# Small per-head normalisation arithmetic (reciprocal square root, head norms, differential-attention output norm) shared between the vector engine and GpSimd

A Trainium2 kernel in Tile, reviewed for correctness before it was run.

## The reference

~~~python
import math
import jax, jax.numpy as jnp
from jax import lax
import numpy as np
D_MODEL = 1024
BATCH = 1
SEQ = 1024
DEPTH = 2
N_EVEN = (DEPTH + 1) // 2
N_ODD = DEPTH // 2
QBLK = 128
EPS = 1e-6
MASK_VALUE = -1e30
A_WIDTH = D_MODEL // 2
A_HEAD_DIM = 64
A_HEADS = A_WIDTH // (2 * A_HEAD_DIM)
B_WIDTH = D_MODEL - A_WIDTH
POOL_WINDOWS = (2, 4, 8, 16)
B_GROUPS = len(POOL_WINDOWS)
B_GROUP_DIM = B_WIDTH // B_GROUPS
AB_IN = 3 * A_WIDTH + B_WIDTH
C_HEAD_DIM = 64
C_Q_HEADS = D_MODEL // C_HEAD_DIM
C_KV_HEADS = 2
C_GROUP = C_Q_HEADS // C_KV_HEADS
C_WINDOW = 128
C_IN = (C_Q_HEADS + 2 * C_KV_HEADS) * C_HEAD_DIM
D_FF = 2816
CONV_W = 3
kernel_name = "hybrid_diffattn_pool_swa_sink_convffn"
def rms_norm(x, g):
    xf = x.astype(jnp.float32)
    y = xf * lax.rsqrt(jnp.mean(xf * xf, axis=-1, keepdims=True) + EPS)
    return (y * g.astype(jnp.float32)).astype(x.dtype)
def alibi_slopes(n):
    return 2.0 ** (-8.0 * jnp.arange(1, n + 1, dtype=jnp.float32) / n)
def diff_attention(q, k, v, lam, lam_init, sub_g):
    B, S = q.shape[0], q.shape[1]
    nb = S // QBLK
    scale = A_HEAD_DIM ** -0.5
    slopes = alibi_slopes(A_HEADS)
    kf = k.astype(jnp.float32)
    vf = v.astype(jnp.float32)
    key_pos = jnp.arange(S)
    qb = q.reshape(B, nb, QBLK, A_HEADS, 2, A_HEAD_DIM).transpose(1, 0, 2, 3, 4, 5)
    def block(args):
        qi, i = args
        qpos = i * QBLK + jnp.arange(QBLK)
        rel = (qpos[:, None] - key_pos[None, :]).astype(jnp.float32)
        bias = jnp.where(rel[None] >= 0, -slopes[:, None, None] * rel[None], MASK_VALUE)
        s = jnp.einsum('bqhmd,bkhmd->bhmqk', qi.astype(jnp.float32), kf) * scale + bias[None, :, None]
        p = jax.nn.softmax(s, axis=-1)
        attn = p[:, :, 0] - lam * p[:, :, 1]
        return jnp.einsum('bhqk,bkhe->bqhe', attn, vf)
    o = lax.map(block, (qb, jnp.arange(nb)))
    o = o.transpose(1, 0, 2, 3, 4).reshape(B, S, A_HEADS, 2 * A_HEAD_DIM)
    o = rms_norm(o, sub_g) * (1.0 - lam_init)
    return o.reshape(B, S, A_WIDTH)
def pool_mixer(u, w_group, scale):
    B, S = u.shape[0], u.shape[1]
    uf = u.astype(jnp.float32)
    cs = jnp.pad(lax.cumsum(uf, axis=1), ((0, 0), (1, 0), (0, 0)))
    pos = jnp.arange(S)
    outs = []
    for g, w in enumerate(POOL_WINDOWS):
        lo_c, hi_c = g * B_GROUP_DIM, (g + 1) * B_GROUP_DIM
        csg = cs[:, :, lo_c:hi_c]
        start = jnp.maximum(pos + 1 - w, 0)
        win_sum = csg[:, 1:] - csg[:, start]
        cnt = jnp.minimum(pos + 1, w).astype(jnp.float32)
        outs.append(win_sum / cnt[None, :, None] - uf[:, :, lo_c:hi_c])
    pooled = jnp.stack(outs, axis=2)
    mixed = jnp.einsum('bsgc,gcd->bsgd', pooled, w_group.astype(jnp.float32))
    return mixed.reshape(B, S, B_WIDTH) * scale.astype(jnp.float32)
def sliding_window_attention(q, k, v, sinks):
    B, S = q.shape[0], q.shape[1]
    nb = S // QBLK
    scale = C_HEAD_DIM ** -0.5
    slopes = alibi_slopes(C_Q_HEADS).reshape(C_KV_HEADS, C_GROUP)
    sink = sinks.astype(jnp.float32).reshape(C_KV_HEADS, C_GROUP)[None, :, :, None, None]
    pad = ((0, 0), (QBLK, 0), (0, 0), (0, 0))
    kp = jnp.pad(k.astype(jnp.float32), pad)
    vp = jnp.pad(v.astype(jnp.float32), pad)
    qb = q.reshape(B, nb, QBLK, C_KV_HEADS, C_GROUP, C_HEAD_DIM).transpose(1, 0, 2, 3, 4, 5)
    a_idx = jnp.arange(QBLK)[:, None]
    j_idx = jnp.arange(2 * QBLK)[None, :]
    rel = QBLK + a_idx - j_idx
    alibi = -slopes[:, :, None, None] * rel.astype(jnp.float32)
    def block(args):
        qi, i = args
        kb = lax.dynamic_slice_in_dim(kp, i * QBLK, 2 * QBLK, axis=1)
        vb = lax.dynamic_slice_in_dim(vp, i * QBLK, 2 * QBLK, axis=1)
        key_pos = (i - 1) * QBLK + j_idx
        valid = (rel >= 0) & (rel < C_WINDOW) & (key_pos >= 0)
        bias = jnp.where(valid, alibi, MASK_VALUE)
        s = jnp.einsum('bqhgd,bkhd->bhgqk', qi.astype(jnp.float32), kb) * scale + bias
        m = jnp.maximum(jnp.max(s, axis=-1, keepdims=True), sink)
        p = jnp.exp(s - m)
        denom = jnp.sum(p, axis=-1, keepdims=True) + jnp.exp(sink - m)
        return jnp.einsum('bhgqk,bkhd->bqhgd', p / denom, vb)
    o = lax.map(block, (qb, jnp.arange(nb)))
    return o.transpose(1, 0, 2, 3, 4, 5).reshape(B, S, C_Q_HEADS * C_HEAD_DIM)
def diff_pool_layer(x, layer_idx, norm_g, w_in, q_g, k_g, lam_p, sub_g, w_group, pool_scale, w_out):
    B, S = x.shape[0], x.shape[1]
    proj = rms_norm(x, norm_g) @ w_in
    q, k, v, u = jnp.split(proj, [A_WIDTH, 2 * A_WIDTH, 3 * A_WIDTH], axis=-1)
    q = rms_norm(q.reshape(B, S, A_HEADS, 2, A_HEAD_DIM), q_g)
    k = rms_norm(k.reshape(B, S, A_HEADS, 2, A_HEAD_DIM), k_g)
    v = v.reshape(B, S, A_HEADS, 2 * A_HEAD_DIM)
    lam_init = 0.8 - 0.6 * math.exp(-0.3 * layer_idx)
    lp = lam_p.astype(jnp.float32)
    lam = jnp.exp(jnp.sum(lp[0] * lp[1])) - jnp.exp(jnp.sum(lp[2] * lp[3])) + lam_init
    a_out = diff_attention(q, k, v, lam, lam_init, sub_g)
    b_out = pool_mixer(u, w_group, pool_scale)
    mix = jnp.concatenate([a_out.astype(jnp.float32), b_out], axis=-1).astype(x.dtype)
    return x + mix @ w_out
def swa_layer(x, norm_g, w_in, q_g, k_g, sinks, w_out):
    B, S = x.shape[0], x.shape[1]
    proj = rms_norm(x, norm_g) @ w_in
    kv_w = C_KV_HEADS * C_HEAD_DIM
    q, k, v = jnp.split(proj, [C_Q_HEADS * C_HEAD_DIM, C_Q_HEADS * C_HEAD_DIM + kv_w], axis=-1)
    q = rms_norm(q.reshape(B, S, C_KV_HEADS, C_GROUP, C_HEAD_DIM), q_g)
    k = rms_norm(k.reshape(B, S, C_KV_HEADS, C_HEAD_DIM), k_g)
    v = v.reshape(B, S, C_KV_HEADS, C_HEAD_DIM)
    o = sliding_window_attention(q, k, v, sinks).astype(x.dtype)
    return x + o @ w_out
def conv_glu_ffn(x, norm_g, w_up, conv_w, conv_b, w_down):
    S = x.shape[1]
    h = rms_norm(x, norm_g) @ w_up
    hp = jnp.pad(h, ((0, 0), (CONV_W - 1, 0), (0, 0)))
    c = conv_b
    for j in range(CONV_W):
        c = c + conv_w[j] * hp[:, j:j + S]
    gate, up = jnp.split(c, 2, axis=-1)
    return x + (jax.nn.silu(gate) * up) @ w_down
def setup_inputs(seed: int = 0) -> dict:
    key = jax.random.key(seed)
    ks = jax.random.split(key, 24)
    f32 = jnp.float32
    nrm = lambda k, shape, s: jax.random.normal(k, shape, f32) * s
    return {
        "x": nrm(ks[0], (BATCH, SEQ, D_MODEL), 1.0),
        "ab_norm": 1.0 + nrm(ks[1], (N_EVEN, D_MODEL), 0.02),
        "ab_w_in": nrm(ks[2], (N_EVEN, D_MODEL, AB_IN), D_MODEL ** -0.5),
        "a_q_norm": 1.0 + nrm(ks[3], (N_EVEN, A_HEAD_DIM), 0.02),
        "a_k_norm": 1.0 + nrm(ks[4], (N_EVEN, A_HEAD_DIM), 0.02),
        "a_lambda": nrm(ks[5], (N_EVEN, 4, A_HEAD_DIM), 0.1),
        "a_sub_norm": 1.0 + nrm(ks[6], (N_EVEN, 2 * A_HEAD_DIM), 0.02),
        "b_w_group": nrm(ks[7], (N_EVEN, B_GROUPS, B_GROUP_DIM, B_GROUP_DIM), B_GROUP_DIM ** -0.5),
        "b_scale": 1.0 + nrm(ks[8], (N_EVEN, B_WIDTH), 0.1),
        "ab_w_out": nrm(ks[9], (N_EVEN, A_WIDTH + B_WIDTH, D_MODEL), (A_WIDTH + B_WIDTH) ** -0.5),
        "c_norm": 1.0 + nrm(ks[10], (N_ODD, D_MODEL), 0.02),
        "c_w_in": nrm(ks[11], (N_ODD, D_MODEL, C_IN), D_MODEL ** -0.5),
        "c_q_norm": 1.0 + nrm(ks[12], (N_ODD, C_HEAD_DIM), 0.02),
        "c_k_norm": 1.0 + nrm(ks[13], (N_ODD, C_HEAD_DIM), 0.02),
        "c_sinks": nrm(ks[14], (N_ODD, C_Q_HEADS), 0.5),
        "c_w_out": nrm(ks[15], (N_ODD, C_Q_HEADS * C_HEAD_DIM, D_MODEL), (C_Q_HEADS * C_HEAD_DIM) ** -0.5),
        "f_norm": 1.0 + nrm(ks[16], (DEPTH, D_MODEL), 0.02),
        "f_w_up": nrm(ks[17], (DEPTH, D_MODEL, 2 * D_FF), D_MODEL ** -0.5),
        "f_conv": nrm(ks[18], (DEPTH, CONV_W, 2 * D_FF), CONV_W ** -0.5),
        "f_conv_b": nrm(ks[19], (DEPTH, 2 * D_FF), 0.02),
        "f_w_down": nrm(ks[20], (DEPTH, D_FF, D_MODEL), D_FF ** -0.5),
    }
def reference(x, ab_norm, ab_w_in, a_q_norm, a_k_norm, a_lambda, a_sub_norm, b_w_group, b_scale,
              ab_w_out, c_norm, c_w_in, c_q_norm, c_k_norm, c_sinks, c_w_out,
              f_norm, f_w_up, f_conv, f_conv_b, f_w_down):
    for layer in range(DEPTH):
        if layer % 2 == 0:
            e = layer // 2
            x = diff_pool_layer(x, layer, ab_norm[e], ab_w_in[e], a_q_norm[e], a_k_norm[e],
                                a_lambda[e], a_sub_norm[e], b_w_group[e], b_scale[e], ab_w_out[e])
        else:
            o = layer // 2
            x = swa_layer(x, c_norm[o], c_w_in[o], c_q_norm[o], c_k_norm[o], c_sinks[o], c_w_out[o])
        x = conv_glu_ffn(x, f_norm[layer], f_w_up[layer], f_conv[layer], f_conv_b[layer], f_w_down[layer])
    return x
_drawn_inputs = setup_inputs
def setup_inputs(seed=0):
    import zlib
    import numpy as np
    out = dict(_drawn_inputs(seed))
    spreads = {}
    factors = {'a_q_norm': 5.07,
     'a_k_norm': 6.421,
     'a_sub_norm': 5.006,
     'c_norm': 8.0,
     'c_q_norm': 8.0,
     'c_k_norm': 8.0,
     'f_norm': 3.395,
     'f_conv_b': 3.419,
     'c_sinks': 64.0}
    for name, (base, spread) in spreads.items():
        noise = np.random.default_rng([zlib.crc32(name.encode()), seed]).standard_normal(out[name].shape)
        drawn = base * np.exp(spread * noise) if base else spread * noise
        out[name] = __import__('jax').numpy.asarray(drawn.astype(out[name].dtype))
    for name, factor in factors.items():
        out[name] = (out[name] * factor).astype(out[name].dtype)
    return out
~~~

## The kernel before

This version passed the check below.

Parts that the change does not touch are left out, as marked.

~~~python
import math
from contextlib import ExitStack
from itertools import islice
import numpy as np
import concourse.bacc as _bacc
import concourse.bass as bass
import concourse.tile as tile
from concourse import mybir
from concourse.bass_utils import run_bass_kernel_spmd as _run
from concourse._compat import with_exitstack
F32 = mybir.dt.float32
F32R = mybir.dt.float32r
I32 = mybir.dt.int32
AF = mybir.ActivationFunctionType
ALU = mybir.AluOpType
AX = mybir.AxisListType
P = 128
D = 1024
S = 1024
ND = D // P
NB = S // P
HALF = 512
NF = 22
EPS = 1e-6
BIG = 1e30
AH = 4
LAM_INIT = 0.8 - 0.6 * math.exp(-0.3 * 0)
WINDOWS = (2, 4, 8, 16)
NG = 4
RATES_A = (0.75, 0.75, 0.7, 1.5)
RATES_C = (0.6, 0.6, 0.6, 1.5)
SPLIT_A = 20
SPLIT_C = 2
RATE_OUT = 1.3
TAIL0 = 1
SLOT = 2 * P + 1
PRE_C = 6
PRE_G = (0, 0, 1, 0)
O_DVE = 0
CLAIM2 = 1
CLAIM = 1
TAIL1 = 6
UPB = 'qd'
CH = 1
X0 = 2
SQ = 2
W0 = 1
W1 = 1
ACC_DVE = ()
LO_IN = 0
LO_UP = 0
LO_OUT = 0
PAR_NORM = 0
PAR_AQ, PAR_AK, PAR_SUB, PAR_CQ, PAR_CK = 32, 33, 34, 35, 36
PAR_BS = 37
PAR_SINK = 41
PAR_N = 57
class Trunk:
    def __init__(self, ctx, tc, I, out):
        self.tc, self.nc, self.I, self.out = tc, tc.nc, I, out
        mk = lambda name, bufs, **k: ctx.enter_context(tc.tile_pool(name=name, bufs=bufs, **k))
        self.pc = mk("const", 1)
        self.pt = mk("small", 4)
        self.pa = mk("acts", 1)
        self.ps = mk("psum", 1, space=bass.MemoryType.PSUM)
# ... lines 66 to 69 left out
    BUFS = {"x": 8, "xg": 16, "rbc": 1, "wr": 2, "ws": 8}
    MIX_A = {"t": 5, "g": 9}
    MIX_C = {"t": 4, "g": 10}
    UP = {"snap": 4, "T": 12}
    DOWN = {"gr": 4, "g": 8}
    def enter(self, bufs):
        self.leave()
        self.n += 1
        self.scope = self.tc.tile_pool(name=f"scope_{self.n}", bufs=1, reuse_waits="tile")
        self.pr, self.bufs = self.scope.__enter__(), bufs
    def leave(self):
        if self.scope is not None:
            self.scope.__exit__(None, None, None)
            self.scope = None
    def big(self, tag, dt=F32, shape=(P, 1024)):
        self.n += 1
        pool, bufs = (self.pa, self.BUFS) if tag in self.BUFS else (self.pr, self.bufs)
        return pool.tile(list(shape), dt, name=f"{tag}_{self.n}", tag=tag, bufs=bufs[tag])
    def half(self, dt=F32, shape=(P, 512)):
        self.n += 1
        return self.pa.tile(list(shape), dt, name=f"hf_{self.n}", tag="hf", bufs=4)
    def small(self, cols, tag, dt=F32, bufs=2):
        self.n += 1
        return self.pt.tile([P, cols], dt, name=f"{tag}_{self.n}", tag=tag, bufs=bufs)
    BANKS = {"s": 3, "q": 3, "d": 2}
    def bank(self, tag="q"):
        self.n += 1
        return self.ps.tile([P, 512], F32, name=f"ps{tag}_{self.n}", tag="ps" + tag, bufs=self.BANKS[tag])
    def mm3(self, out, pairs):
        k = 0
        n = 3 * len(pairs)
        for (ah, al), (bh, bl) in pairs:
            for a, b in ((ah, bh), (ah, bl), (al, bh)):
                self.nc.tensor.matmul(out, a, b, start=(k == 0), stop=(k == n - 1))
                k += 1
    def urgent(self, offset=4000):
        return self.tc.high_priority(offset=offset)
    def split(self, raw, hi, lo, eng=None):
        nc = self.nc
        nc.scalar.activation(hi, raw, AF.Copy)
        (eng or nc.vector).tensor_tensor(out=lo, in0=raw, in1=hi.bitcast(F32), op=ALU.subtract)
    def weave(self, main, side, rate):
        credit = 0.0
        for cost in main:
            credit += cost * rate
            while credit > 0:
                step = next(side, None)
                if step is None:
                    break
                credit -= step
    @staticmethod
    def drain(gen):
        for _ in gen:
            pass
    def load_split(self, src, tag="ws", shape=(P, 1024), eng=None, stage="wr"):
        nc = self.nc
        raw = self.big(stage, F32, shape)
        nc.sync.dma_start(raw[:], src)
        hi = self.big(tag, F32R, shape)
        lo = self.big(tag, F32R, shape)
        with self.urgent():
            self.split(raw[:], hi[:], lo[:], eng or nc.gpsimd)
        return hi, lo
    def rsqrt(self, out, z, cols):
        nc = self.nc
        seed = self.small(cols, "seed", I32, bufs=1)
        nc.vector.tensor_scalar(seed[:], z.bitcast(I32), -0.5, float(0x5F3759DF), ALU.mult, ALU.add)
        zh = self.small(cols, "zh", bufs=1)
        nc.vector.tensor_scalar(zh[:], z, -0.5, None, ALU.mult)
        y = seed[:].bitcast(F32)
        for it in range(3):
            t = self.small(cols, "nt", bufs=1)
            nc.vector.tensor_tensor(out=t[:], in0=y, in1=y, op=ALU.mult)
            nc.vector.tensor_tensor(out=t[:], in0=t[:], in1=zh[:], op=ALU.mult)
            if it < 2:
                yn = self.small(cols, "ny")
                dst = yn[:]
            else:
                dst = out
            nc.vector.scalar_tensor_tensor(
                out=dst, in0=t[:], scalar=1.5, in1=y, op0=ALU.add, op1=ALU.mult)
            y = dst
    def setup(self):
        nc, I = self.nc, self.I
        c = lambda name, cols, dt=F32: self.pc.tile([P, cols], dt, name=name, tag=name)
        self.cnt = c("cnt", 16)
        nc.sync.dma_start(self.cnt[:], I["counts"])
        nc.vector.reciprocal(self.cnt[:], self.cnt[:])
        self.gq = c("gq", 2)
        nc.vector.tensor_scalar(self.gq[:, 0:1], self.par[:, PAR_AQ:PAR_AQ + 1], -0.125, None, ALU.mult)
        nc.vector.tensor_scalar(self.gq[:, 1:2], self.par[:, PAR_CQ:PAR_CQ + 1], -0.125, None, ALU.mult)
        self.subg = c("subg", 1)
        nc.vector.tensor_scalar(
            self.subg[:], self.par[:, PAR_SUB:PAR_SUB + 1], 1.0 - LAM_INIT, None, ALU.mult)
        self.nsink = c("nsink", 16)
        nc.vector.tensor_scalar(
            self.nsink[:], self.par[:, PAR_SINK:PAR_SINK + 16], -1.0, None, ALU.mult)
    def setup_lambda(self):
        nc, I = self.nc, self.I
        c = lambda name, cols: self.pc.tile([P, cols], F32, name=name, tag=name)
        lam = self.half()
        nc.sync.dma_start(lam[:, :256], I["lam"])
        lp = lam[:, :256].rearrange("p (a b d) -> p a b d", a=2, b=2)
        pv = lam[:, 256:384].rearrange("p (a d) -> p a d", a=2)
        nc.vector.tensor_tensor(out=pv, in0=lp[:, :, 0, :], in1=lp[:, :, 1, :], op=ALU.mult)
        ls = c("lamsum", 2)
        nc.vector.tensor_reduce(ls[:], pv, axis=AX.X, op=ALU.add)
        le = c("lamexp", 2)
        nc.scalar.activation(le[:], ls[:], AF.Exp)
        self.neglam = c("neglam", 1)
        nc.vector.scalar_tensor_tensor(
            out=self.neglam[:], in0=le[:, 1:2], scalar=LAM_INIT, in1=le[:, 0:1],
            op0=ALU.subtract, op1=ALU.subtract)
    def norm_begin(self, idx, rbc=True):
        self.nidx = idx
        self.nxg = [(self.big("xg", F32R), self.big("xg", F32R)) for _ in range(ND)]
        self.nacc = [None, None]
        self.nr = self.small(NB, "r", bufs=2)
        self.nrbc = self.big("rbc") if rbc else None
    def norm_feed(self, d, h, x):
        nc = self.nc
# ... lines 191 to 198 left out
        if d == 0:
            self.nacc[h] = sq
        else:
            acc = self.nacc[h]
            nc.vector.tensor_tensor(out=acc[:], in0=acc[:], in1=sq[:], op=ALU.add)
    def norm_stats(self, h):
        nc = self.nc
        acc = self.nacc[h]
        pt = self.bank("d")
        for b in range(4):
            nc.tensor.transpose(pt[:, b * P:(b + 1) * P], acc[:, b * P:(b + 1) * P], self.idn[:])
        ms = self.small(4, "ms")
        nc.vector.tensor_reduce(ms[:], pt[:].rearrange("p (b f) -> p b f", b=4), axis=AX.X, op=ALU.add)
        z = self.small(4, "z")
        nc.vector.tensor_scalar(z[:], ms[:], 1.0 / D, EPS, ALU.mult, ALU.add)
        r = self.nr[:, 4 * h:4 * h + 4]
        self.rsqrt(r, z[:], 4)
        if self.nrbc is None:
            return
        pb = self.bank("d")
# ... lines 219 to 226 left out
    def contract(self, ws, gs, x, after=None, banks="dq", halves=(0, 1)):
        nc = self.nc
        order = [(d, h) for d in range(ND) for h in range(2)]
        if after is not None:
            order = [(d, h) for h in halves for d in range(ND)]
        for n, (d, h) in enumerate(order):
# ... lines 233 to 237 left out
                with self.urgent():
                    nc.vector.tensor_tensor(out=xs, in0=po[:], in1=xs, op=ALU.add)
                if after is not None:
                    after(d, h, xs)
                    if d == ND - 1:
                        after(None, h, None)
    def scaled_begin(self, idx, spill):
        self.nidx, self.nspill = idx, spill
        self.nxg = [[self.big("xg", F32R, (P, 2, HALF)) for _ in range(2)] for _ in range(ND)]
        self.nacc = [None, None]
        self.nr = self.small(NB, "r", bufs=2)
        self.nrbc = self.big("rbc")
        self.nx = [None] * ND
    def split2(self, raw, pair):
        self.split(raw, pair[:, 0, :], pair[:, 1, :])
    def scaled_feed(self, x):
        nc = self.nc
        def after(d, h, xs):
            with self.urgent(8000):
                if d is not None:
                    nc.scalar.dma_start(self.nspill[d * P:(d + 1) * P, h * HALF:(h + 1) * HALF], xs)
                    sq = self.half()
                    nc.scalar.activation(sq[:], xs, AF.Square)
                    if d == 0:
                        self.nacc[h] = sq
                    else:
                        acc = self.nacc[h]
                        nc.vector.tensor_tensor(out=acc[:], in0=acc[:], in1=sq[:], op=ALU.add)
                    return
                self.norm_stats(h)
# ... lines 268 to 275 left out
    def ffn_up(self, layer, x, gd):
# ... lines 277 to 279 left out
        conv = self.pc.tile([P, 8 * NF], F32, name=f"conv_{self.n}", tag="conv", bufs=1)
        nc.sync.dma_start(conv[:], I["conv"][layer])
        HL = (P, 2, HALF)
# ... lines 283 to 291 left out
        def product(bank, pairs, start=True, open=False):
            n, k = 3 * 4 * len(pairs), 0
            for op, bs in pairs:
                for d in range(4):
                    ah, al = (op[:, t, d * P:(d + 1) * P] for t in range(2))
                    bh, bl = (bs[d][:, t, :] for t in range(2))
                    for a, b in ((ah, bh), (ah, bl), (al, bh)):
                        nc.tensor.matmul(bank[:], a, b, start=start and k == 0, stop=k == n - 1,
                                         skip_group_check=open)
                        k += 1
        def convolve(hr, f, tag):
# ... lines 303 to 305 left out
            nc.vector.scalar_tensor_tensor(
                out=c[:, 1:], in0=hr[:, :S - 1], scalar=cw(1), in1=c[:, 1:], op0=ALU.mult, op1=ALU.add)
            nc.vector.scalar_tensor_tensor(
                out=c[:, 2:], in0=hr[:, :S - 2], scalar=cw(0), in1=c[:, 2:], op0=ALU.mult, op1=ALU.add)
            return c
        def gate(hr, i, tag):
# ... lines 312 to 317 left out
        B = [[[xg[4 * kh + d][h] for d in range(4)] for h in range(2)] for kh in range(2)]
# ... lines 319 to 354 left out
        for d in range(4):
            x11, x12, x22 = x[d][:, h0], x[d][:, h1], x[d + 4][:, h1]
            for dst, src, tag in ((T1, x11, "T"), (T2, x22, "T"), (T3, x12, "T")):
                t = self.big(tag, F32R, HL)
                self.split2(src, t)
                dst.append(t)
        for h, k, bank in ((0, 0, "s"), (1, 0, "q"), (0, 1, "s"), (1, 1, "q")):
            plain(2, h, k, bank, "x")
# ... lines 363 to 368 left out
        RIGHT = {1: B[0][0], 2: B[1][0], 3: B[1][1], 4: T4, 5: T1, 6: T2, 7: T3}
        seq = [(1, first), (2, first)]
        for i in range(first, NF):
            seq += [(6, i), (5, i), (7, i)]
            seq += [(1, i + 1)] if i + 1 < NF else []
            seq += [(4, i)]
            seq += [(2, i + 1)] if i + 1 < NF else []
            seq += [(3, i)]
        st = {}
# ... lines 378 to 381 left out
        def prepare(p, i):
# ... lines 383 to 388 left out
            elif p == 6:
                s["S1"] = total(ru[:, h0], ru[:, h1], ALU.add)
                s["S2"] = total(s["S1"][:], rg[:, h0], ALU.subtract)
                src = s["S2"][:]
# ... lines 393 to 396 left out
            elif p == 4:
                src = ru[:, h1]
            else:
                src = total(rg[:, h1], s["S2"][:], ALU.subtract)[:]
            s[p] = operand(src)
        def snap(bank):
            t = self.big("snap", F32, (P, HALF))
            nc.scalar.activation(t[:], bank[:], AF.Copy)
            return t
        def add(out, a, bank):
            nc.vector.tensor_tensor(out=out, in0=a[:], in1=bank[:], op=ALU.add)
        def step(p, i):
            s = st[i]
# ... lines 410 to 419 left out
            elif p == 7:
                run(s["X"], False, True)
                with self.urgent():
                    u3 = snap(s["X"])
                    s["up"] = self.big("x")
                    add(s["up"][:, h1], u3, s["Y"])
            elif p == 4:
                run(s["X"], False, True)
# ... lines 428 to 430 left out
            elif p == 2:
                z = self.bank("d")
                run(z, True, False)
                with self.urgent():
                    s["gt"] = self.big("x")
                    add(s["gt"][:, h0], s["u1"], z)
            elif p == 5:
                s["Y"] = self.bank("q")
                run(s["Y"], True, True)
            else:
                run(s["Y"], False, True)
                with self.urgent():
                    add(s["gt"][:, h1], s["u2"], s["Y"])
                finish(gate(s["gt"], i, "x"), s["cu"], i)
        raws[first], raws[first + 1] = load(first), load(first + 1)
# ... lines 446 to 454 left out
    def ffn_down(self, layer, xs, gd, after, begin=lambda: None):
        nc, I = self.nc, self.I
        def fetch(i):
            ws, gs = [], []
            for k in range(2):
                for lst, tag, stage, src in (
                        (gs, "g", "gr", gd[(i + k) * P:(i + k + 1) * P, :]),
                        (ws, "ws", "wr", I["w_down"][layer, i + k])):
                    if i == 0 and lst is gs:
                        tag = stage = "xg"
                    raw = self.big(stage)
                    (nc.gpsimd if lst is gs else nc.sync).dma_start(raw[:], src)
                    hi, lo = self.big(tag, F32R), self.big(tag, F32R)
                    with self.urgent():
# ... lines 469 to 473 left out
        for d in range(ND):
            nc.gpsimd.dma_start(x[d][:], xs[d * P:(d + 1) * P, :])
        for i in range(0, NF - 2, 2):
            ws, gs = nxt
            nxt = fetch(i + 2)
            self.drain(self.contract(ws, [self.halves(g) for g in gs], x, banks="dqsdqsqs"))
        ws, gs = nxt
        begin()
        return lambda h: self.contract(ws, [self.halves(g) for g in gs], x, after, "qd", (h,))
    def in_weights(self, src, eng=None):
        return [self.load_split(src[k], shape=(P, 4, 256), eng=eng) for k in range(2)]
    def in_tokens(self, w, xg, b, bank):
        po = self.bank(bank)
        out = po[:, 0:256]
        n = 0
        for d in range(ND):
            wh, wl = w[d // 4]
            xh, xl = (t[:, b * P:(b + 1) * P] for t in xg[d])
            for a, m in ((xh, wh), (xh, wl), (xl, wh)):
                self.nc.tensor.matmul(out, a, m[:, d % 4, :], start=(n == 0), stop=(n == 23))
                n += 1
        return out, po[:, 256:]
    def head_stats(self, po, sq, ms, raw):
        nc = self.nc
        with self.urgent():
            nc.scalar.activation(raw, po, AF.Copy)
            nc.scalar.activation(sq, po, AF.Square)
            nc.vector.tensor_reduce(
                ms, sq.rearrange("p (g e) -> p g e", e=64), axis=AX.X, op=ALU.add)
    def head_norm(self, ms, r, k, raws, blocks):
        nc = self.nc
        cols = NB * k
        msv = ms[:].rearrange("p (b k) -> p b k", k=k)
        rb = r[:, :, None].to_broadcast([P, NB, k])
        z = self.small(cols, "hz", bufs=1)
        zv = z[:].rearrange("p (b k) -> p b k", k=k)
        nc.vector.tensor_tensor(out=zv, in0=msv, in1=rb, op=ALU.mult)
        nc.vector.tensor_tensor(out=zv, in0=zv, in1=rb, op=ALU.mult)
        nc.vector.tensor_scalar(z[:], z[:], 1.0 / 64, EPS, ALU.mult, ALU.add)
        R = self.small(cols, "hr", bufs=1)
        self.rsqrt(R[:], z[:], cols)
        Rv = R[:].rearrange("p (b k) -> p b k", k=k)
        nc.vector.tensor_tensor(out=Rv, in0=Rv, in1=rb, op=ALU.mult)
        for i, raw in enumerate(raws):
            v = raw[:].rearrange("p (b k e) -> p b k e", b=blocks, k=k)
            nc.vector.tensor_tensor(
                out=v, in0=v,
                in1=Rv[:, i * blocks:(i + 1) * blocks, :, None].to_broadcast([P, blocks, k, 64]),
                op=ALU.mult)
    def stack_q(self, get, gain, dsts):
        nc = self.nc
        for h in range(2):
            pt = self.bank()
            for b in range(4):
                nc.tensor.transpose(pt[:, b * P:(b + 1) * P], get(4 * h + b), self.idn[:])
            sl = slice(h * HALF, (h + 1) * HALF)
            for m, dst in enumerate(dsts):
                rows, other = slice(m * 64, (m + 1) * 64), slice((1 - m) * 64, (2 - m) * 64)
                nc.scalar.activation(dst[rows, sl], pt[rows, :], AF.Copy, scale=gain[rows, :])
                nc.vector.scalar_tensor_tensor(
                    out=dst[other, sl], in0=pt[rows, :], scalar=gain[rows, :], in1=dst[rows, sl].bitcast(F32),
                    op0=ALU.mult, op1=ALU.subtract)
    def stack_k(self, get, gain, his, los):
        nc = self.nc
        for h in range(2):
            pt = self.bank()
            for b in range(4):
                nc.tensor.transpose(pt[:, b * P:(b + 1) * P], get(4 * h + b), self.idn[:])
            sl = slice(h * HALF, (h + 1) * HALF)
            for m, hi in enumerate(his):
                rows, other = slice(m * 64, (m + 1) * 64), slice((1 - m) * 64, (2 - m) * 64)
                nc.scalar.activation(hi[rows, sl], pt[rows, :], AF.Copy, scale=gain[rows, :])
                nc.scalar.activation(hi[other, sl], pt[rows, :], AF.Copy, scale=gain[rows, :])
# ... lines 547 to 552 left out
    def scores(self, out, m, q, k, qs, ks):
        nc = self.nc
        his, los = k
        lo = los[m % len(los)]
        rows = slice(0, P) if len(los) > 1 else slice(m * 64, (m + 1) * 64)
        nc.tensor.matmul(out, q[:, qs], his[m][:, ks], start=True, stop=False)
        nc.tensor.matmul(out, q[rows, qs], lo[rows, ks], start=False, stop=True)
    def project_qk(self, w, norm, raws, bank="d", tag="x"):
        xg, r, _ = norm
        raws += [self.big(tag), self.big("x")]
        if CLAIM:
            for raw in raws:
                self.claim(raw)
        ms = self.small(NB * 4, "hms", bufs=2)
        for b in range(NB):
            po, sq = self.in_tokens(w, xg, b, bank)
            self.head_stats(po, sq, ms[:, 4 * b:4 * b + 4],
                            raws[b // 4][:, (b % 4) * 256:(b % 4 + 1) * 256])
            if b == NB - 1:
                self.head_norm(ms, r, 4, raws, 4)
            yield 2.6
    def project_v(self, w, norm, raws, tag="x", bank="d"):
        xg, r, _ = norm
        raws += [self.big(tag), self.big("x")]
        for b in range(NB):
            po, _ = self.in_tokens(w, xg, b, bank)
            with self.urgent():
                self.nc.scalar.activation(
                    raws[b // 4][:, (b % 4) * 256:(b % 4 + 1) * 256], po, AF.Copy, scale=r[:, b:b + 1])
            yield 2.6
    def split_v(self, raws, h):
        vs = []
        for i in range(2):
            v = self.big("g", F32R, (P, 4, 2, P))
            src = raws[i][:].rearrange("p (b h e) -> p b h e", b=4, h=2)[:, :, h, :]
            self.split(src, v[:, :, 0, :], v[:, :, 1, :])
            vs.append(v)
        return vs
    def a_attend(self, h, raws, vs, o, before, tails):
        nc, I = self.nc, self.I
        tab = self.big("t")
        nc.sync.dma_start(tab[:], I["tab_a"][h])
        q = [self.big("g", F32R) for _ in range(2)]
        k = ([self.big("g", F32R) for _ in range(2)], [self.big("g", F32R) for _ in range(2)])
        get = lambda o: (lambda b: raws[b // 4][:, (b % 4) * 256 + o:(b % 4) * 256 + o + P])
        self.stack_q(get(0), self.gq[:, 0:1], q)
        self.stack_k(get(P), self.par[:, PAR_AK:PAR_AK + 1], *k)
        yield 8.0
        ms = self.small(NB, "oms")
        e2 = self.small(NB, "oe2")
        for j in range(NB):
            n = (j + 1) * P
            if j == TAIL0:
                before()
            if j == TAIL1 - CH:
                self.a_norm(o, ms, e2, 0)
            if j == TAIL1:
                self.a_turn(o, 0)
                yield 1.0
            l = self.small(2, "l")
            ps = []
            for m in range(2):
                p = self.big("t")
                low = 3e38
                for c in range(0, n, HALF):
                    w = min(HALF, n - c)
                    e = max(w, 256)
                    s = self.bank("s")
                    self.scores(s[:, :e], m, q[m], k, slice(j * P, (j + 1) * P), slice(c, c + e))
                    mn = self.small(1, "mn")
                    nc.vector.tensor_tensor_reduce(
                        out=p[:, c:c + w], in0=s[:, :w], in1=tab[:, S - n + c:S - n + c + w],
                        scale=1.0, scalar=low, op0=ALU.add, op1=ALU.min, accum_out=mn[:])
                    low = mn[:]
                nc.scalar.activation(p[:, :n], p[:, :n], AF.Exp, bias=mn[:], scale=-1.0,
                                     accum_out=l[:, m:m + 1])
                ps.append(p)
                yield 0.3 + 0.14 * (j + 1)
            rl = self.small(2, "rl")
            nc.vector.reciprocal(rl[:], l[:])
            nc.vector.scalar_tensor_tensor(
                out=e2[:, j:j + 1], in0=l[:, 0:1], scalar=EPS, in1=l[:, 0:1], op0=ALU.mult, op1=ALU.mult)
            al = self.small(1, "al")
            nc.vector.scalar_tensor_tensor(
                out=al[:], in0=l[:, 0:1], scalar=self.neglam[:], in1=rl[:, 1:2],
                op0=ALU.mult, op1=ALU.mult)
            at = ps[0]
            nc.vector.scalar_tensor_tensor(
                out=at[:, :n], in0=ps[1][:, :n], scalar=al[:], in1=at[:, :n], op0=ALU.mult, op1=ALU.add)
            pts = []
            for c in range(0, n, HALF):
                w = min(HALF, n - c)
                pt = self.bank()
                for kb in range(w // P):
                    nc.tensor.transpose(
                        pt[:, kb * P:(kb + 1) * P], at[:, c + kb * P:c + (kb + 1) * P], self.idn[:])
                pts.append((c, w, pt))
            po = self.bank()
            for c, w, pt in pts:
                th, tl = self.half(F32R), self.half(F32R)
                self.split(pt[:, :w], th[:, :w], tl[:, :w])
                for kb in range(w // P):
                    b = c // P + kb
                    v = vs[b // 4][:, b % 4].rearrange("p t e -> p (t e)")
                    for t, tt in enumerate((th, tl)):
                        nc.tensor.matmul(po[:, :256], tt[:, kb * P:(kb + 1) * P], v,
                                         start=(b == 0 and t == 0), stop=(b == j and t == 1))
            ob = o[:, j * P:(j + 1) * P]
            nc.vector.tensor_reduce(
                ob, po[:, :256].rearrange("p (t e) -> p e t", t=2), axis=AX.X, op=ALU.add)
            nc.scalar.activation(po[:, 256:384], ob, AF.Square, scale=P ** -0.5,
                                 accum_out=ms[:, j:j + 1])
            yield 0.8 + 0.28 * (j + 1)
        self.a_norm(o, ms, e2, 1)
        if h == AH - 1:
            self.a_turn(o, 1, "d")
        else:
            tails.append(lambda: self.a_turn(o, 1))
    def a_norm(self, o, ms, e2, c):
        nc = self.nc
        bs, sl = slice(4 * c, 4 * c + 4), slice(c * HALF, (c + 1) * HALF)
        z = self.small(4, "oz")
        nc.vector.tensor_tensor(out=z[:], in0=ms[:, bs], in1=e2[:, bs], op=ALU.add)
        R = self.small(4, "oR")
        self.rsqrt(R[:], z[:], 4)
        ov = o[:, sl].rearrange("p (b e) -> p b e", b=4)
        nc.vector.tensor_tensor(
            out=ov, in0=ov, in1=R[:, :, None].to_broadcast([P, 4, P]), op=ALU.mult)
    def a_turn(self, o, c, bank="q"):
        nc = self.nc
        sl = slice(c * HALF, (c + 1) * HALF)
        pt = self.bank(bank)
        for b in range(4):
            nc.tensor.transpose(pt[:, b * P:(b + 1) * P], o[:, (4 * c + b) * P:(4 * c + b + 1) * P], self.idn[:])
        nc.scalar.activation(o[:, sl], pt[:], AF.Copy, scale=self.subg[:])
    def a_pools(self, w, norm):
        nc = self.nc
        xg, _, rbc = norm
        us = [None] * 4
        def into(g, h, pu):
            if h == 0:
                us[g] = self.big("x")
            sl = slice(h * HALF, (h + 1) * HALF)
            nc.vector.tensor_tensor(out=us[g][:, sl], in0=pu[:], in1=rbc[:, sl], op=ALU.mult)
        def product(g, h, d, pu):
            sl = slice(h * HALF, (h + 1) * HALF)
            wh, wl = (t[:, d * P:(d + 1) * P] for t in w[g])
            xh, xl = (t[:, sl] for t in xg[d])
            for n, (a, b) in enumerate(((wh, xh), (wh, xl), (wl, xh))):
                nc.tensor.matmul(pu[:], a, b, start=d + n == 0, stop=d == ND - 1 and n == 2)
        for two in ((0, 1), (2, 3)):
            pus = [self.bank("s"), self.bank("q")]
            for d in range(ND):
                for g, pu in zip(two, pus):
                    product(g, 0, d, pu)
            for g, pu in zip(two, pus):
                into(g, 0, pu)
        for g in range(4):
# ... lines 711 to 714 left out
            yield us[g]
    def a_mix(self, g, u, wg, dst):
        nc = self.nc
        win = WINDOWS[g]
        s, step = u, 1
        while step < win:
            t = self.big("t")
            nc.vector.tensor_tensor(out=t[:, step:], in0=s[:, step:], in1=s[:, :S - step], op=ALU.add)
            nc.scalar.activation(t[:, :step], s[:, :step], AF.Copy)
            s, step = t, 2 * step
# ... lines 725 to 735 left out
        for h in range(2):
# ... lines 737 to 739 left out
            nc.scalar.activation(m[:, sl], po[:], AF.Copy, scale=self.par[:, PAR_BS + g:PAR_BS + g + 1])
        nc.sync.dma_start(dst, m[:])
    def load_x(self, src):
        x = [self.big("x") for _ in range(ND)]
# ... lines 744 to 753 left out
    def claim(self, t):
        self.nc.gpsimd.memset(t[:, 0:1] if len(t.shape) == 2 else t[:, 0, 0:1], 0.0)
    def split_half(self, m, pair, h):
        sl = slice(h * HALF, (h + 1) * HALF)
# ... lines 758 to 769 left out
    def split_mix(self, m, tag):
        hi, lo = self.big(tag, F32R), self.big(tag, F32R)
        for h in range(2):
            sl = slice(h * HALF, (h + 1) * HALF)
            self.split(m[:, sl], hi[:, sl], lo[:, sl], self.nc.gpsimd)
        return hi, lo
    def layer_a(self, w, norm, bd, after):
        I = self.I
# ... lines 778 to 796 left out
        self.setup_lambda()
        qk = [[] for _ in range(AH)]
        va, vb = [], []
        wv = self.in_weights(I["a_v"][0])
# ... lines 801 to 812 left out
        def project_out():
# ... lines 814 to 816 left out
            for ks in ((4, 5, 6, 7), (0, 1)):
                ws, ms = [], []
                for k in ks:
                    ws.append(self.load_split(I["a_out"][k]))
                    if k < 4:
                        ms.append(am[k])
                        continue
                    raw = self.big("wr")
                    nc.sync.dma_start(raw[:], bd[(k - 4) * P:(k - 3) * P, :])
                    ms.append(self.split_mix(raw, "xg"))
                yield from self.contract(ws, [self.halves(m) for m in ms], x, banks="d")
        side, out_side = dense(), project_out()
        mixes = [self.big("x") for _ in range(AH - 1)] + [self.big("rbc")]
        self.claim(mixes[0])
        for h in range(AH):
            if h < AH - 2:
                self.claim(mixes[h + 1])
            vs = self.split_v((va, vb)[h // 2], h % 2)
            def before(h=h):
                if h > 0:
                    tails[h - 1]()
                if h == AH - 1:
                    am[2] = self.split_mix(mixes[2], "xg")
            main = self.a_attend(h, qk[h], vs, mixes[h], before, tails)
            self.weave(islice(main, SPLIT_A if h == 2 else 2 + 3 * TAIL1 if h == 3 else None), side, RATES_A[h])
            if h == 2:
                self.drain(side)
# ... lines 844 to 847 left out
        def last(h, after):
            if h == 0:
                ws.extend(self.load_split(I["a_out"][2 + i]) for i in range(2))
            return self.contract(ws, [self.halves(am[i]) for i in (2, 3)], x, after, "qs" if h else "q", (h,))
        ws = []
        self.finish(x, main, side, last, after, RATES_A[3],
                    lambda: self.split_half(mixes[3], am[3], 1))
        return x
    def c_project_kv(self, w, norm, bank="s"):
        nc = self.nc
        xg, r, _ = norm
        raw = self.big("x")
        ms = self.small(NB * 2, "hms", bufs=2)
        vh, vl = self.big("g", F32R), self.big("g", F32R)
        for b in range(NB):
            po, sq = self.in_tokens(w, xg, b, bank)
            sl = slice(b * P, (b + 1) * P)
            self.head_stats(po[:, :P], sq[:, :P], ms[:, 2 * b:2 * b + 2], raw[:, sl])
            nc.scalar.activation(vh[:, sl], po[:, P:], AF.Copy, scale=r[:, b:b + 1])
            nc.vector.scalar_tensor_tensor(
                out=vl[:, sl], in0=po[:, P:], scalar=r[:, b:b + 1], in1=vh[:, sl].bitcast(F32),
                op0=ALU.mult, op1=ALU.subtract)
        self.head_norm(ms, r, 2, [raw], NB)
        k = ([self.big("g", F32R) for _ in range(2)], [self.big("g", F32R) for _ in range(2)])
        self.stack_k(lambda b: raw[:, b * P:(b + 1) * P], self.par[:, PAR_CK:PAR_CK + 1], *k)
# ... lines 873 to 879 left out
    def c_attend(self, g, heads, k, v, o, ahead):
# ... lines 881 to 885 left out
        yield 5.0
        for j in range(NB):
            if j == PRE_C:
                ahead()
            p = self.big("t", F32, (P, 4 * SLOT))
            sv = [self.bank("s") for _ in range(2)]
            pv = p[:].rearrange("p (i c) -> p i c", i=4)
            c0 = 0 if j == 0 else (j - 1) * P
            w = P if j == 0 else 2 * P
            k0 = 2 * P - w
            nc.scalar.activation(pv[:, :, 2 * P:], self.nsink[:, 4 * g:4 * g + 4, None], AF.Copy)
            mn = self.small(4, "cmn")
            l = self.small(4, "cl")
            rl = l
            for i in range(4):
                self.scores(sv[i // 2][:, (i % 2) * 256:(i % 2 + 1) * 256], i // 2, q[i], k,
                            slice(j * P, (j + 1) * P), slice(c0, c0 + 256))
                nc.vector.tensor_tensor_reduce(
                    out=pv[:, i, k0:2 * P], in0=sv[i // 2][:, (i % 2) * 256:(i % 2) * 256 + w], in1=tabv[:, i, k0:], scale=1.0,
                    scalar=self.nsink[:, 4 * g + i:4 * g + i + 1], op0=ALU.add, op1=ALU.min,
                    accum_out=mn[:, i:i + 1])
                nc.scalar.activation(pv[:, i, k0:], pv[:, i, k0:], AF.Exp, bias=mn[:, i:i + 1],
                                     scale=-1.0, accum_out=l[:, i:i + 1])
                if i % 2:
                    nc.vector.reciprocal(rl[:, i - 1:i + 1], l[:, i - 1:i + 1])
                    for n in (i - 1, i):
                        nc.vector.tensor_scalar(
                            pv[:, n, k0:2 * P], pv[:, n, k0:2 * P], rl[:, n:n + 1], None, ALU.mult)
            nk = w // P
            pts = []
# ... lines 916 to 933 left out
            for kv in range(2):
                rows = slice(64 * kv, 64 * kv + 64)
                dst = o[j // 4][rows, :, oc]
                src = po[rows, kv * 256:(kv + 1) * 256].rearrange("p (t q) -> p t q", t=2)
                if kv < O_DVE:
# ... lines 939 to 942 left out
    def layer_c(self, w0, norm, before, xd, after):
        I = self.I
# ... lines 945 to 1018 left out
    def run(self):
        I = self.I
        xd = [self.pd.tile([D, S], F32, name=f"xd{i}", tag=f"xd{i}") for i in range(3)]
        gd = [self.pd.tile([NF * P, S], F32, name=f"gd{i}", tag=f"gd{i}") for i in range(2)]
# ... lines 1023 to 1026 left out
        self.par = self.pc.tile([P, PAR_N], F32, name="par", tag="par")
# ... lines 1028 to 1033 left out
        self.idn = self.pc.tile([P, P], F32, name="idn", tag="idn")
# ... lines 1035 to 1043 left out
        bd = self.pd.tile([512, S], F32, name="bd", tag="bd")
# ... lines 1045 to 1072 left out
def _constants():
# ... lines 1074 to 1087 left out
    counts = np.tile(np.arange(1, 17, dtype=np.float32)[None], (P, 1))
    return tab_a, tab_c.reshape(NG, P, 1024), counts, np.eye(P, dtype=np.float32)
def kernel(x, ab_norm, ab_w_in, a_q_norm, a_k_norm, a_lambda, a_sub_norm, b_w_group, b_scale,
           ab_w_out, c_norm, c_w_in, c_q_norm, c_k_norm, c_sinks, c_w_out,
           f_norm, f_w_up, f_conv, f_conv_b, f_w_down):
    A = lambda a: np.asarray(a)
    C = np.ascontiguousarray
# ... lines 1095 to 1136 left out
    for i, (k, v) in enumerate(ins.items()):
        aps[k] = nc.dram_tensor(f"in_{i}_dram", v.shape, mybir.dt.from_np(v.dtype), kind="ExternalInput").ap()
    out = nc.dram_tensor("out_0_dram", (D, S), F32, kind="ExternalOutput").ap()
# ... lines 1140 to 1145 left out
~~~

## The change

The change takes load off the vector engine by running the small column arithmetic of `head_norm`, `a_norm` and `rsqrt` on GpSimd where latency allows. `rsqrt` gains an `eng` argument and keeps separate scratch tags for the two engines, so chains on both can proceed independently. On GpSimd the fused Newton step becomes an add followed by a multiply. In `a_attend` the softmax sums of a head are collected in one `ls` tile, so the epsilon term is formed once per four blocks in `a_norm` instead of once per block.

~~~diff
--- before.py
+++ after.py
@@ -129,26 +129,27 @@
         lo = self.big(tag, F32R, shape)
         with self.urgent():
             self.split(raw[:], hi[:], lo[:], eng or nc.gpsimd)
         return hi, lo
-    def rsqrt(self, out, z, cols):
-        nc = self.nc
-        seed = self.small(cols, "seed", I32, bufs=1)
+    def rsqrt(self, out, z, cols, eng=None):
+        nc = self.nc
+        eng = eng or nc.vector
+        tag = "v" if eng is nc.vector else "p"
+        seed = self.small(cols, "seed" + tag, I32, bufs=1)
         nc.vector.tensor_scalar(seed[:], z.bitcast(I32), -0.5, float(0x5F3759DF), ALU.mult, ALU.add)
-        zh = self.small(cols, "zh", bufs=1)
+        zh = self.small(cols, "zh" + tag, bufs=1)
         nc.vector.tensor_scalar(zh[:], z, -0.5, None, ALU.mult)
         y = seed[:].bitcast(F32)
         for it in range(3):
-            t = self.small(cols, "nt", bufs=1)
-            nc.vector.tensor_tensor(out=t[:], in0=y, in1=y, op=ALU.mult)
-            nc.vector.tensor_tensor(out=t[:], in0=t[:], in1=zh[:], op=ALU.mult)
-            if it < 2:
-                yn = self.small(cols, "ny")
-                dst = yn[:]
+            t = self.small(cols, "nt" + tag, bufs=1)
+            eng.tensor_tensor(out=t[:], in0=y, in1=y, op=ALU.mult)
+            eng.tensor_tensor(out=t[:], in0=t[:], in1=zh[:], op=ALU.mult)
+            dst = self.small(cols, "ny" + tag, bufs=1)[:] if it < 2 else out
+            if eng is nc.vector:
+                eng.scalar_tensor_tensor(out=dst, in0=t[:], scalar=1.5, in1=y, op0=ALU.add, op1=ALU.mult)
             else:
-                dst = out
-            nc.vector.scalar_tensor_tensor(
-                out=dst, in0=t[:], scalar=1.5, in1=y, op0=ALU.add, op1=ALU.mult)
+                eng.tensor_scalar(t[:], t[:], 1.5, None, ALU.add)
+                eng.tensor_tensor(out=dst, in0=t[:], in1=y, op=ALU.mult)
             y = dst
     def setup(self):
         nc, I = self.nc, self.I
         c = lambda name, cols, dt=F32: self.pc.tile([P, cols], dt, name=name, tag=name)
@@ -506,15 +507,16 @@
         msv = ms[:].rearrange("p (b k) -> p b k", k=k)
         rb = r[:, :, None].to_broadcast([P, NB, k])
         z = self.small(cols, "hz", bufs=1)
         zv = z[:].rearrange("p (b k) -> p b k", k=k)
-        nc.vector.tensor_tensor(out=zv, in0=msv, in1=rb, op=ALU.mult)
-        nc.vector.tensor_tensor(out=zv, in0=zv, in1=rb, op=ALU.mult)
-        nc.vector.tensor_scalar(z[:], z[:], 1.0 / 64, EPS, ALU.mult, ALU.add)
+        eng = nc.gpsimd
+        eng.tensor_tensor(out=zv, in0=msv, in1=rb, op=ALU.mult)
+        eng.tensor_tensor(out=zv, in0=zv, in1=rb, op=ALU.mult)
+        eng.tensor_scalar(z[:], z[:], 1.0 / 64, EPS, ALU.mult, ALU.add)
         R = self.small(cols, "hr", bufs=1)
-        self.rsqrt(R[:], z[:], cols)
+        self.rsqrt(R[:], z[:], cols, eng)
         Rv = R[:].rearrange("p (b k) -> p b k", k=k)
-        nc.vector.tensor_tensor(out=Rv, in0=Rv, in1=rb, op=ALU.mult)
+        eng.tensor_tensor(out=Rv, in0=Rv, in1=rb, op=ALU.mult)
         for i, raw in enumerate(raws):
             v = raw[:].rearrange("p (b k e) -> p b k e", b=blocks, k=k)
             nc.vector.tensor_tensor(
                 out=v, in0=v,
@@ -598,19 +600,19 @@
         self.stack_q(get(0), self.gq[:, 0:1], q)
         self.stack_k(get(P), self.par[:, PAR_AK:PAR_AK + 1], *k)
         yield 8.0
         ms = self.small(NB, "oms")
-        e2 = self.small(NB, "oe2")
+        ls = self.small(2 * NB, "ls")
         for j in range(NB):
             n = (j + 1) * P
             if j == TAIL0:
                 before()
             if j == TAIL1 - CH:
-                self.a_norm(o, ms, e2, 0)
+                self.a_norm(o, ms, ls, 0, nc.gpsimd)
             if j == TAIL1:
                 self.a_turn(o, 0)
                 yield 1.0
-            l = self.small(2, "l")
+            l = ls[:, 2 * j:2 * j + 2]
             ps = []
             for m in range(2):
                 p = self.big("t")
                 low = 3e38
@@ -627,15 +629,13 @@
                 nc.scalar.activation(p[:, :n], p[:, :n], AF.Exp, bias=mn[:], scale=-1.0,
                                      accum_out=l[:, m:m + 1])
                 ps.append(p)
                 yield 0.3 + 0.14 * (j + 1)
-            rl = self.small(2, "rl")
-            nc.vector.reciprocal(rl[:], l[:])
-            nc.vector.scalar_tensor_tensor(
-                out=e2[:, j:j + 1], in0=l[:, 0:1], scalar=EPS, in1=l[:, 0:1], op0=ALU.mult, op1=ALU.mult)
+            rl = self.small(1, "rl")
+            nc.vector.reciprocal(rl[:], l[:, 1:2])
             al = self.small(1, "al")
             nc.vector.scalar_tensor_tensor(
-                out=al[:], in0=l[:, 0:1], scalar=self.neglam[:], in1=rl[:, 1:2],
+                out=al[:], in0=l[:, 0:1], scalar=self.neglam[:], in1=rl[:],
                 op0=ALU.mult, op1=ALU.mult)
             at = ps[0]
             nc.vector.scalar_tensor_tensor(
                 out=at[:, :n], in0=ps[1][:, :n], scalar=al[:], in1=at[:, :n], op0=ALU.mult, op1=ALU.add)
@@ -662,20 +662,23 @@
                 ob, po[:, :256].rearrange("p (t e) -> p e t", t=2), axis=AX.X, op=ALU.add)
             nc.scalar.activation(po[:, 256:384], ob, AF.Square, scale=P ** -0.5,
                                  accum_out=ms[:, j:j + 1])
             yield 0.8 + 0.28 * (j + 1)
-        self.a_norm(o, ms, e2, 1)
+        self.a_norm(o, ms, ls, 1, nc.vector if h == AH - 1 else nc.gpsimd)
         if h == AH - 1:
             self.a_turn(o, 1, "d")
         else:
             tails.append(lambda: self.a_turn(o, 1))
-    def a_norm(self, o, ms, e2, c):
+    def a_norm(self, o, ms, ls, c, eng):
         nc = self.nc
         bs, sl = slice(4 * c, 4 * c + 4), slice(c * HALF, (c + 1) * HALF)
         z = self.small(4, "oz")
-        nc.vector.tensor_tensor(out=z[:], in0=ms[:, bs], in1=e2[:, bs], op=ALU.add)
+        l0 = ls[:].rearrange("p (b m) -> p b m", m=2)[:, bs, 0]
+        eng.tensor_tensor(out=z[:], in0=l0, in1=l0, op=ALU.mult)
+        eng.tensor_scalar(z[:], z[:], EPS, None, ALU.mult)
+        eng.tensor_tensor(out=z[:], in0=z[:], in1=ms[:, bs], op=ALU.add)
         R = self.small(4, "oR")
-        self.rsqrt(R[:], z[:], 4)
+        self.rsqrt(R[:], z[:], 4, eng)
         ov = o[:, sl].rearrange("p (b e) -> p b e", b=4)
         nc.vector.tensor_tensor(
             out=ov, in0=ov, in1=R[:, :, None].to_broadcast([P, 4, P]), op=ALU.mult)
     def a_turn(self, o, c, bank="q"):
~~~

## The check

The check is the build for the chip, then a run in the instruction-level simulator with its race detector on. The run must end, and the outputs must be finite and agree with the reference within bounds. The ways it can end:

A. it passes
B. a data race: two accesses to the same memory (SBUF, PSUM or DRAM) that nothing orders, a PSUM bank conflict among them
C. a semaphore race: a wait that different increments can meet, or an increment or clear that is not ordered with a wait and can change what the wait sees
D. deadlock or hang: instructions wait on each other for ever, whether the build finds the cycle, the simulator stops, or the run times out
E. NaN or inf turns up in an output or on the way
F. wrong values: finite, but they differ from the reference by more than the check allows
G. a read of memory that was never written or still holds another tile's data, or an access out of bounds
H. the build refuses the kernel: no space, an operand or instruction that the hardware rules do not allow, or a check of the builder such as low-precision accumulation
I. the chip stops the program with an error

## The review, before the run

**Scratch tiles in `rsqrt` (highest risk).** The old code allocated `yn = self.small(cols, "ny")`, which takes the default `bufs=2`. The new line is `dst = self.small(cols, "ny" + tag, bufs=1)[:] if it < 2 else out`. Tracing one call on the vector path:

- it=0: `y` is the seed. Tile A of tag `nyv` is first written by the `scalar_tensor_tensor`, reading `t` and the seed. A takes the only slot, and `y` becomes A.
- it=1: `t = y*y` reads A, then `t *= zh`. `dst` is a new tile B of tag `nyv`. Its first write is `eng.scalar_tensor_tensor(out=dst, in0=t[:], scalar=1.5, in1=y, ...)` with `y` = A.
- B needs a slot at that write. The tag has one slot and A holds it. A is released only after all its accessors, and this same instruction is one of them. The instruction waits for a release that waits for the instruction.

The need is two live tiles (A read while B is written) against one slot. Python aliasing does not help: A and B come from two `tile()` calls, so this is not an in-place update of one tile.

The GpSimd branch has the same shape. `eng.tensor_tensor(out=dst, in0=t[:], in1=y, op=ALU.mult)` first-writes B while reading A under tag `nyp`. If `eng is nc.vector` took the other branch, the result would be the same.

Every call runs it=0 and it=1, and `norm_stats` calls `self.rsqrt(r, z[:], 4)` unconditionally, so no configuration avoids it. Reordering cannot help, because the dependency is inside one instruction.

**Other scratch tags.** `nt` with one slot is safe. A new `t` is first written by `y*y`, which does not read the old `t`, whose last reader is the previous Newton step. `seed` and `zh` are allocated once per call, and their last readers do not write a successor of the same tag. `hz` and `hr` also appear once per call.

**`ls` tile.** It has 16 columns; `l = ls[:, 2 * j:2 * j + 2]` covers columns 0 to 15 over eight trips. `a_norm(…, 0)` runs at j = 5 and reads blocks 0–3, already written. `a_norm(…, 1)` runs after the loop and reads blocks 4–7. Both `accum_out=l[:, m:m + 1]` writes precede the reads in the trace. Two slots cover consecutive heads, and `ls` has no self-dependency across tiles.

**Engine ordering.** `z` is written by GpSimd and read by the vector seed and `zh` steps. `t` is then formed on GpSimd and `R` is read by the vector multiply. All are Tile tiles, so Tile places the waits. No explicit semaphore is added.

**Hardware rules.** The moved operands (`ms`, `r`, `z`, `R`, `ls`) are SBUF tiles. The Trainium skill's "PSUM — Partial Sum Buffer" page bars GpSimd from PSUM, and no moved instruction touches it. The bit-trick seed stays on vector, and the GpSimd operations are plain tensor-tensor and tensor-scalar.

**Numerics.** `(l*EPS)*l` becomes `(l*l)*EPS`. With `l` at most about 1024 there is no overflow. `(t+1.5)*y` in two operations is the same Newton step. `rl` shrinks to one column, and `in1=rl[:]` matches the old `rl[:, 1:2]`.

**Space.** The added tags are a few dozen bytes per partition.

Least trust: the `"ny" + tag, bufs=1` allocation across Newton iterations 0 and 1. This should be found while the build assigns slots, before any simulation.

Chances: A 5%, B 1%, C 1%, D 87%, E 1%, F 1%, G 1%, H 3%, I 0%.

Forecast: D

## The result

The version deadlocked.

~~~text
DeadlockException: Deadlock detected!
Tile conv_2643_14325 (needed by I-14326, InstDMACopy from kernel.py::282) is waiting for a slot of tag 'conv' of pool 'const' (bufs=1); all of that tag's slots are held by conv_1058_5012.
Tile nyv_57_220 (needed by I-221, InstTensorScalarPtr from kernel.py::148) is waiting for a slot of tag 'nyv' of pool 'small' (bufs=1); all of that tag's slots are held by nyv_55_215.
Tile pss_104_505 (needed by I-506, InstMatmult from kernel.py::705) is waiting for a slot of tag 'pss' of pool 'psum' (bufs=3); all of that tag's slots are held by pss_82_311, pss_86_365, pss_90_419.
Tile ws_132_652 (needed by I-654, InstActivation from kernel.py::109) is waiting for a slot of tag 'ws' of pool 'acts' (bufs=8); all of that tag's slots are held by ws_18_110, ws_19_111, ws_21_118, ws_22_119, ws_93_473, ws_94_474, ws_96_479, ws_97_480.
Tile wr_157_920 (needed by I-921, InstDMACopy from kernel.py::127) is waiting for a slot of tag 'wr' of pool 'acts' (bufs=2); all of that tag's slots are held by wr_131_650, wr_134_656.
If the tiles on a line above must be live at the same time, raise bufs= for their tag or give some of them another tag.
  line 1143, in kernel: with tile.TileContext(nc, schedule_with_timeline_sim=True) as tc:
~~~

## The repair

A later version passed the same check. Against the failing version:

~~~diff
--- before.py
+++ after.py
@@ -130,26 +130,25 @@
         with self.urgent():
             self.split(raw[:], hi[:], lo[:], eng or nc.gpsimd)
         return hi, lo
     def rsqrt(self, out, z, cols, eng=None):
         nc = self.nc
         eng = eng or nc.vector
         tag = "v" if eng is nc.vector else "p"
         seed = self.small(cols, "seed" + tag, I32, bufs=1)
         nc.vector.tensor_scalar(seed[:], z.bitcast(I32), -0.5, float(0x5F3759DF), ALU.mult, ALU.add)
-        zh = self.small(cols, "zh" + tag, bufs=1)
-        nc.vector.tensor_scalar(zh[:], z, -0.5, None, ALU.mult)
+        nc.vector.tensor_scalar(z, z, -0.5, None, ALU.mult)
         y = seed[:].bitcast(F32)
         for it in range(3):
             t = self.small(cols, "nt" + tag, bufs=1)
             eng.tensor_tensor(out=t[:], in0=y, in1=y, op=ALU.mult)
-            eng.tensor_tensor(out=t[:], in0=t[:], in1=zh[:], op=ALU.mult)
-            dst = self.small(cols, "ny" + tag, bufs=1)[:] if it < 2 else out
+            eng.tensor_tensor(out=t[:], in0=t[:], in1=z, op=ALU.mult)
+            dst = self.small(cols, "ny" + tag)[:] if it < 2 else out
             if eng is nc.vector:
                 eng.scalar_tensor_tensor(out=dst, in0=t[:], scalar=1.5, in1=y, op0=ALU.add, op1=ALU.mult)
             else:
                 eng.tensor_scalar(t[:], t[:], 1.5, None, ALU.add)
                 eng.tensor_tensor(out=dst, in0=t[:], in1=y, op=ALU.mult)
             y = dst
     def setup(self):
         nc, I = self.nc, self.I
         c = lambda name, cols, dt=F32: self.pc.tile([P, cols], dt, name=name, tag=name)
~~~

## Which parts matter

Each of these was run through the same check:

- only the part of the repair at lines 145 to 146 (from `eng.tensor_tensor(out=t[:], in0=t[:], in1=zh[:], op=ALU.mult)`) of the failing version: was refused by the build ("ValueError: Not enough space for pool "scope_1943" with 56.125 kb per partition, max_allocated=0 in MemoryType.SB. There was 56 kb per partition left /   Pool allocated at kernel.py:79 /   line 1144, in kernel: trunk_kernel(tc, aps, out)")

## Why

The fault is the slot count in `dst = self.small(cols, "ny" + tag, bufs=1)[:] if it < 2 else out`. The version before used `yn = self.small(cols, "ny")`, which takes the default of two slots. Each of the first two Newton iterations makes a new `ny` tile, and iteration 1 reads the old one in the instruction that writes the new one.

The tile names show which two tiles met. `small` counts `self.n` up once per tile. Inside one `rsqrt` call, iteration 0 makes a `ny` tile, then iteration 1 makes an `nt` tile and a `ny` tile. That gives `nyv_55`, an `ntv` tile numbered 56, and `nyv_57`.

The second numbers fit as well, if tiles and instructions share that counter:
- 215 is the first tile.
- 216 is its writing instruction.
- 217 is the `nt` tile.
- 218 and 219 are the two `tensor_tensor` calls.
- 220 is the second `ny` tile.
- 221 is the `scalar_tensor_tensor` at line 148.

In code order the holder comes first. `nyv_55` is written in iteration 0 and becomes `y`. In iteration 1 it is read by `t = y*y` and again, as `in1=y`, by I-221. I-221 is also the first write of `nyv_57`, so it needs a slot of `nyv`, and the only one belongs to `nyv_55`. That slot is released only after every accessor of `nyv_55` has been placed, I-221 among them. I-221 therefore waits for itself, and no reordering helps.

The other lines of the message (`conv`, `pss`, `ws`, `wr`) are most likely work queued behind this. The change does not touch their slot counts and neither does the repair, and the versions before and after both passed with them. The stalled `pss` matmul is the one in `product` of `a_pools`, whose banks are emptied through `rbc`. `norm_stats` takes a bank after its `rsqrt` call when `nrbc` exists, probably to fill `rbc`; those lines are left out.

In the repair, `self.small(cols, "ny" + tag)` restores two slots and removes the cycle: iteration 1 writes the second slot while reading the first, and iteration 2 writes `out`. This is a cure, since two such tiles really are live at once. The passing repair is the evidence for it.

The removal of `zh` pays for that slot in space. A `zh` tile and a `ny` tile have the same columns and dtype in every call, so one `zh` slot less and one `ny` slot more cancel for each tag. At the three call sites shown no printed line reads `z` after `rsqrt`, and the seed reads it earlier, so scaling `z` in place spoils nothing there; the end of `norm_stats` is left out, and the repair passed.

The partial run took the second `ny` slot and `in1=z` but kept `zh`. It was refused for space, 56.125 kb against 56 kb left. That error is reported under line 1144, inside the kernel's body, while the deadlock is reported at the `TileContext` line. The run therefore very probably never reached slot assignment, so it shows the space cost and does not itself show the deadlock gone. It would also have multiplied by an unscaled `z`, a wrong Newton step (not run).

The evidence does not show whether the GpSimd branch deadlocks on `nyp`; the code has the same shape there, but no message names it. The call that owns `nyv_55` is not printed either; `norm_stats` fits best, since the other visible vector call belongs to the last attention head.

## On a chip

No program of the failing version reached a chip or the simulator, because the build stopped while assigning slots. This rests on the tool message and the code; the versions that passed in the simulator do update a tile in place, as with `out=t[:], in0=t[:]`, so what the build refuses here is two tiles in one slot, not an instruction that reads what it overwrites.

## The review in hindsight

The review was right in letter and cause. The deciding step was following `y` from one iteration into the next: "A is released only after all its accessors, and this same instruction is one of them." It also saw that `nt` with one slot is safe, because its new tile is first written by an instruction that does not read the old one.

Its space check was too loose. It wrote "The added tags are a few dozen bytes per partition". `head_norm` calls `rsqrt` with `cols = NB * k`, which is 32 for the attention heads. Each of the four GpSimd scratch tags is then 128 bytes, 512 in all. Before padding, that is offset by the old tags, whose five 128-byte slots become four vector slots of 16 bytes in the calls shown. The failing version still fitted, but the partial run shows that a second `ny` slot beside `zh` does not. Multiplying `cols` by four bytes and by the slots of each tag would have shown the sizes, though not how little room was left.

## What to carry to other kernels

When a change lowers `bufs` or renames a tag, find each instruction that first-writes a new tile of the tag and see whether it also reads the previous one. If it does, one slot can never be enough, and the scheduler cannot reorder its way out. In a deadlock message with several lines, look first for a waiter whose own instruction reads the holder; the other lines may only be queued behind it. Before restoring a slot, count its bytes at the tag's widest tile, since the repair can be refused for space.
